# A change to a kernel

A Trainium2 kernel in raw Bass. Each change is traced through the code before it is run; then its result is given, and at the end why.

## The inputs

From the reference program:

~~~python
D_MODEL = 1024
BATCH = 1
SEQ = 1024
DEPTH = 2
GRID_W = 64
CTX_LEN = 256
N_EVEN = (DEPTH + 1) // 2
N_ODD = DEPTH // 2
D_FF = -(-(8 * D_MODEL) // (3 * 256)) * 256
NORM_EPS = 1e-6
D_HY = D_MODEL // 2
HY_ORDER = 2
HY_SHORT = 3
HY_EMB = 33
HY_BANDS = (HY_EMB - 1) // 2
HY_FILTER_ORDER = 64
HY_FAST_DECAY = 0.3
HY_SLOW_DECAY = 1.5
HY_TARGET = 1e-2
MLA_HEADS = 8
MLA_NOPE = 64
MLA_ROPE = 32
MLA_V = 64
MLA_Q_RANK = 384
MLA_KV_RANK = 256
MLA_SCALE = (MLA_NOPE + MLA_ROPE) ** -0.5
ROPE_AXIS = MLA_ROPE // 2
ROPE_BASE = 10000.0
Q_BLOCK = 128
EVEN_IN = (HY_ORDER + 1) * D_HY + MLA_Q_RANK + MLA_KV_RANK + MLA_ROPE
EVEN_MIX = D_HY + MLA_HEADS * MLA_V
D_RNN = 1280
RG_BLOCKS = 10
RG_BW = D_RNN // RG_BLOCKS
RG_CONV = 4
RG_C = 8.0
kernel_name = 'hybrid_hyena_mla_rglru_flow_block'
~~~

The reference program's inputs, by name, type and shape:

~~~text
x: float32 [1, 1024, 1024]
c: float32 [1, 1024]
ctx: float32 [1, 256, 1024]
c_ctx: float32 [1024]
ada_w: float32 [2, 1024, 6144]
ada_b: float32 [2, 6144]
norm1_g: float32 [2, 1024]
norm2_g: float32 [2, 1024]
ffn_w_in: float32 [2, 1024, 5632]
ffn_w_out: float32 [2, 2816, 1024]
ev_w_in: float32 [1, 1024, 2208]
hy_short_w: float32 [1, 3, 1536]
hy_short_b: float32 [1, 1536]
hy_w1: float32 [1, 33, 64]
hy_b1: float32 [1, 64]
hy_w2: float32 [1, 64, 64]
hy_b2: float32 [1, 64]
hy_w3: float32 [1, 64, 1024]
hy_freq: float32 [1, 64]
hy_bias: float32 [1, 2, 512]
mla_q_norm_g: float32 [1, 384]
mla_w_uq: float32 [1, 384, 768]
mla_kv_norm_g: float32 [1, 256]
mla_w_ukv: float32 [1, 256, 1024]
mla_qk_g_q: float32 [1, 96]
mla_qk_g_k: float32 [1, 96]
ev_w_out: float32 [1, 1024, 1024]
rg_w_in: float32 [1, 1024, 2560]
rg_conv_w: float32 [1, 4, 1280]
rg_conv_b: float32 [1, 1280]
rg_w_a: float32 [1, 2, 10, 128, 128]
rg_b_a: float32 [1, 2, 1280]
rg_w_x: float32 [1, 2, 10, 128, 128]
rg_b_x: float32 [1, 2, 1280]
rg_lambda: float32 [1, 2, 1280]
rg_w_out: float32 [1, 1280, 1024]
~~~

## The kernel

This version passes the check below. Parts that the changes do not touch are left out, as marked.

~~~python
import math
from contextlib import ExitStack, contextmanager
import numpy as np
import concourse.bass as bass
from concourse import mybir
F32 = mybir.dt.float32
F32R = mybir.dt.float32r
ACT = mybir.ActivationFunctionType
ALU = mybir.AluOpType
AX_X = mybir.AxisListType.X
P = 128
D = 1024
KT = D // P
LAT, CTX = 1024, 256
T = LAT + CTX
NT = T // P
# ... lines 17 to 20 left out
GROUPS = HT // HG
D_HY = 512
CT = D_HY // P
Q_RANK, KV_RANK, ROPE = 384, 256, 32
NOPE, VD, HEADS = 64, 64, 8
QD = NOPE + ROPE
LT = (Q_RANK + KV_RANK) // P
MLA_SCALE = QD ** -0.5
D_RNN = 1280
RT = D_RNN // P
HID_F = 64
EMB = 33
GRID_W = 64
BANK = 512
CHUNKS = {T: [(0, 512), (512, 512), (1024, 256)], LAT: [(0, 512), (512, 512)]}
N_LAT, R_LAT, M_LAT = 1536, 12, 8
N_CTX, R_CTX, M_CTX = 384, 3, 2
ORDER_LAT = [0, 6, 1, 2, 3, 4, 5]
ORDER_CTX = [0, 4]
# ... lines 40 to 53 left out
WS = KT * P
W0 = SS0 + T
S0 = W0 + 2 * WS
X0 = S0 + 4 * WS
H0 = X0 + KT * T
R0 = H0 + 2 * KT * T
END = (229368 - BASE) // 32 * 8
ATT0 = END - 4 * T
# ... lines 62 to 68 stand in the diff
    _at += -(-_len // 8) * 8
assert _at <= SS0
class Phase:
    def __init__(self, name, pairs, uses):
        self.name, self.pairs, self.uses = name, pairs, uses
# ... lines 74 to 84 left out
class Steps:
    def __init__(self, eng, sem):
        self.eng, self.sem, self.n, self.extra = eng, sem, 0, 0
    def __call__(self, ins, lag=0):
        self.n += 1
        ins.then_inc(self.sem, 1)
# ... lines 91 to 96 left out
        before = self.n
# ... lines 98 to 102 left out
class Kernel:
    def __init__(self, nc, ctx, dram):
        self.nc, self.ctx, self.d, self.placed = nc, ctx, dram, {}
        self.bank = ctx.enter_context(nc.psum_tensor("bank", [P, 8, BANK], F32))
        self.acc = [self.bank[:, 3 * s:3 * s + 3, :].rearrange("p b n -> p (b n)") for s in range(2)]
        self.w = [self.at(f"w_raw{s}", W0 + s * WS, [P, WS]) for s in range(2)]
        self.w_hi = [self.at(f"w_hi{s}", S0 + 2 * s * WS, [P, WS], F32R) for s in range(2)]
        self.w_lo = [self.at(f"w_lo{s}", S0 + (2 * s + 1) * WS, [P, WS], F32R) for s in range(2)]
        self.x = self.at("x", X0, [P, KT, T])
        self.h_hi = self.at("h_hi", H0, [P, KT, T], F32R)
        self.h_lo = self.at("h_lo", H0 + KT * T, [P, KT, T], F32R)
        self.ss = self.at("ss", SS0, [P, T])
        self.c = c = {name: self.at("c_" + name, at, [P, n]) for name, (at, n) in CONSTS.items()}
        self.ident, self.ones, self.mods, self.coef = c["ident"], c["ones"], c["mods"], c["coef"]
        self.gains, self.ada_b, self.cc, self.silu_c = c["gains"], c["ada_b"], c["cc"], c["silu_c"]
        self.hy_w, self.hy_b, self.hy_bias, self.mlp = c["hy_w"], c["hy_b"], c["hy_bias"], c["mlp"]
        self.g_lat, self.stat, self.rstd = c["g_lat"], c["stat"], c["rstd"]
        self.rg_w, self.rg_b, self.rg_ba = c["rg_w"], c["rg_b"], c["rg_ba"]
        self.rg_lam, self.rg_sp = c["rg_lam"], c["rg_sp"]
        self.w_full = [self.sem(f"weights_landed{s}") for s in range(2)]
        self.split_hi = [self.sem(f"weights_hi{s}") for s in range(2)]
        self.split_lo = [self.sem(f"weights_lo{s}") for s in range(2)]
        self.half_done, self.hi_ready, self.h_mid = self.sem("half_done"), self.sem("hi_ready"), self.sem("h_mid")
        self.acc_full = [self.sem(f"sums_ready{s}") for s in range(2)]
        self.acc_free = [self.sem(f"sums_read{s}") for s in range(2)]
        self.stat_full, self.ms_ready, self.sd_ready = self.sem("stat_full"), self.sem("ms_ready"), self.sem("sd_ready")
        self.rstd_ready, self.bc_full, self.rr_ready = self.sem("rstd_ready"), self.sem("bc_full"), self.sem("rr_ready")
        self.xr_ready, self.h_ready = self.sem("xr_ready"), self.sem("h_ready")
        self.x_new, self.sq_ready, self.ss_done = self.sem("x_new"), self.sem("sq_ready"), self.sem("ss_done")
        self.sqs = 0
    def at(self, name, word, shape, dt=F32):
        key = (word, tuple(shape), str(dt))
        if key not in self.placed:
            self.placed[key] = self.nc.alloc_sbuf_tensor_at(name, shape, dt, offset=BASE + 4 * word)
        return self.placed[key]
    def sem(self, name):
        return self.ctx.enter_context(self.nc.semaphore(name))
# ... lines 140 to 159 left out
def product(k, e, s, out, kt, rhs, tokens, at=0, stride=P, first=True, last=True, ready=None, base=0):
    for kk in range(kt):
# ... lines 162 to 165 left out
        passes = ((k.w_hi[s], hi), (k.w_hi[s], lo), (k.w_lo[s], hi))
# ... lines 167 to 176 left out
    for kk, s in FIRST_ORDER:
# ... lines 178 to 181 left out
        passes = ((k.w_hi[s], hi), (k.w_hi[s], lo), (k.w_lo[s], hi))
# ... lines 183 to 191 left out
    product(k, e, s, k.acc[s], KT, rhs, tokens, ready=ready, base=base).then_inc(k.acc_full[s], 1)
NORM_TILES = [NT, NT, NT, LAT // P]
class Norm:
    def __init__(self, k, n):
        self.n, self.tiles = n, NORM_TILES[n]
        self.tokens = self.tiles * P
        self.chunks = CHUNKS[self.tokens]
        self.rr = k.at(f"rr{n}", R0 + T, [P, T])
        self.xr = k.at(f"xr{n}", R0 + 2 * T, [P, 2, T])
        self.bcs = sum(len(CHUNKS[t * P]) for t in NORM_TILES[:n])
        self.h_base = n * KT
    def tensor(self, k, e):
        if k.sqs:
            e.wait_ge(k.ss_done, k.sqs)
        for j in range(self.tiles):
            mm = e.matmul(k.bank[:, 6, j:j + 1], k.ss[:, j * P:(j + 1) * P], k.ones[:, 0:1], start=True, stop=True)
        mm.then_inc(k.stat_full, 1)
        e.wait_ge(k.rstd_ready, self.n + 1)
        for c, (c0, n) in enumerate(self.chunks):
            if c == 2:
                e.wait_ge(k.rr_ready, self.bcs + 1)
            for j in range(c0 // P, (c0 + n) // P):
                at = j * P - c0
                mm = e.matmul(k.bank[:, 7 - c % 2, at:at + P], k.rstd[:, j:j + 1].to_broadcast([P, P]), k.ident[:, :],
                              start=True, stop=True)
            mm.then_inc(k.bc_full, 1)
    def vector(self, k, e):
        t = self.tiles
        e.wait_ge(k.stat_full, self.n + 1)
        e.tensor_scalar(k.stat[:, 0:t], k.bank[:, 6, 0:t], 1.0 / D, EPS, ALU.mult, ALU.add).then_inc(k.ms_ready, 1)
        e.wait_ge(k.sd_ready, self.n + 1)
        e.reciprocal(k.rstd[:, 0:t], k.stat[:, 0:t]).then_inc(k.rstd_ready, 1)
        e.wait_ge(k.rr_ready, self.bcs + len(self.chunks))
        def low(kk):
            e.wait_ge(k.hi_ready, self.h_base + kk + 1)
            e.tensor_tensor(k.h_lo[:, kk, 0:self.tokens], self.xr[:, kk % 2, 0:self.tokens],
                            k.h_hi[:, kk, 0:self.tokens].bitcast(F32), ALU.subtract).then_inc(k.h_ready, 1)
        for kk in range(KT):
# ... lines 230 to 236 left out
    def scalar(self, k, e):
# ... lines 238 to 240 left out
        for c, (c0, m) in enumerate(self.chunks):
            e.wait_ge(k.bc_full, self.bcs + c + 1)
            e.activation(self.rr[:, c0:c0 + m], k.bank[:, 7 - c % 2, 0:m], ACT.Copy).then_inc(k.rr_ready, 1)
        for kk in range(KT):
            e.wait_ge(k.xr_ready, self.h_base + kk + 1)
            for who, (c0, c1) in enumerate(((0, LAT), (LAT, T))[:1 + (self.tokens > LAT)]):
                at = (n * 2 + who) * 2 * KT + kk
                half = self.xr[:, kk % 2, c0:c1]
                ins = e.activation(half, half, ACT.Identity, scale=k.coef_a(n, who, kk), bias=k.coef_b(n, who, kk))
            ins.then_inc(k.h_mid, 1)
            e.wait_ge(k.h_mid, self.h_base + kk + 1)
            e.activation(k.h_hi[:, kk, 0:self.tokens], self.xr[:, kk % 2, 0:self.tokens], ACT.Copy
                         ).then_inc(k.hi_ready, 1)
ADA_M = 3
ADA_LOADS = 2 * 48 // ADA_M
class Stream:
    def __init__(self, k):
        words = KT * ADA_M * P
        assert H0 + 30080 + ADA_M * P <= END - words and words <= 4 * WS
        self.w = [k.at(f"ada_w{s}", at, [P, KT, ADA_M * P]) for s, at in enumerate((S0, END - words))]
        self.full = [k.sem(f"ada_landed{s}") for s in range(2)]
        self.sums = [k.sem(f"ada_sums{s}") for s in range(2)]
        self.read = [k.sem(f"ada_read{s}") for s in range(2)]
# ... lines 264 to 270 stand in the diff
        for s in range(2):
            e.dma_start(self.w[s][:, :, :], k.d["ada_w"][s]).then_inc(self.full[s], 16)
        with e.Fori(0, ADA_LOADS // 2 - 1) as i:
            for s in range(2):
                e.wait_ge(self.sums[s], i + 1)
                e.dma_start(self.w[s][:, :, :], k.d["ada_w"][i * 2 + (s + 2)]).then_inc(self.full[s], 16)
    def products(self, k, e, count):
        with e.Fori(0, count) as n:
            i = n + self.made
# ... lines 280 to 294 stand in the diff
        with e.Fori(0, count) as n:
# ... lines 296 to 302 stand in the diff
                             ).then_inc(self.stored[s], 1)
        self.copied += count
    def coefficients(self, k, e, steps):
# ... lines 306 to 308 left out
        bias = k.ada_b[:, :].unsqueeze(2).to_broadcast([P, 96, 2])
        steps(e.tensor_tensor(mods, mods, bias, ALU.add))
        for n in range(4):
            gain = k.gains[:, n * KT:(n + 1) * KT]
            for who in range(2):
                shift = mods[:, 24 * n:24 * n + 8, who]
                scale = mods[:, 24 * n + 8:24 * n + 16, who]
# ... lines 316 to 319 left out
def butterfly_lat(e, steps, x, y, t):
    def add(o, a, b, lag=0):
# ... lines 322 to 326 left out
    def scale(o, a, c, lag=0):
# ... lines 328 to 360 left out
SPREAD_LAT = {0: (0,), 6: (1,), 1: (2, 3), 2: (4, 5), 3: (6, 7), 4: (8, 9), 5: (10, 11)}
SPREAD_CTX = {0: (0,), 4: (2, 3)}
# ... lines 363 to 381 left out
def prologue(k):
# ... lines 383 to 395 left out
    names = ["gains", "ada_b", "hy_w", "hy_b", "hy_bias", "g_lat", "rg_w", "rg_b", "rg_ba", "ones"]
    lam, sp = k.rg_lam, k.rg_sp
    x_landed, vectors_landed, others, win_landed, tab_landed = (k.sem(n) for n in (
        "x_landed", "vectors_landed", "constants_landed", "window_landed", "table_landed"))
# ... lines 400 to 403 left out
    C2 = float(np.float32(TWO_PI - C1))
    C3 = float(np.float32(TWO_PI - C1 - C2))
    MAGIC = 1.5 * 2.0 ** 23
    PI = float(np.nextafter(np.float32(math.pi), np.float32(0)))
# ... lines 408 to 414 stand in the diff
    with nc.Block() as block:
        @block.sync
        def _(e):
            e.dma_start(zin[0:EMB, :], d["filter_z"]).then_inc(landed, 16)
            e.dma_start(w12[0:EMB, 0:HID_F], d["hy_w1"]).then_inc(landed, 16)
            e.dma_start(w12[0:HID_F, HID_F:2 * HID_F], d["hy_w2"]).then_inc(landed, 16)
# ... lines 421 to 426 stand in the diff
            e.dma_start(k.x[:, :, :], d["x"]).then_inc(x_landed, 16)
            e.dma_start(tab[:, :], d["tab_f"]).then_inc(tab_landed, 16)
            for name in names:
# ... lines 430 to 434 left out
        def _(e):
            for s in range(2):
                e.sem_inc(k.acc_free[s], 1)
                e.sem_inc(k.acc_full[s], 1)
            e.wait_ge(landed, 64)
            for c, n in CHUNKS[T]:
                mm = e.matmul(k.acc[0][0:HID_F, c:c + n], w12[0:EMB, 0:HID_F], zin[0:EMB, c:c + n], start=True, stop=True)
            mm.then_inc(mm_full, 1)
            e.wait_ge(silu_ready, 1)
            e.wait_ge(ident_landed, 16)
            e.wait_ge(sin_ready, 1)
            for c, n in CHUNKS[T]:
                mm = e.matmul(k.acc[0][0:HID_F, c:c + n], w12[0:HID_F, HID_F:2 * HID_F], tmp[0:HID_F, c:c + n],
                              start=True, stop=True)
            mm.then_inc(mm_full, 1)
            e.wait_ge(sin_ready, 2)
            e.wait_ge(w3_landed, 16)
            for order in range(2):
# ... lines 453 to 461 left out
                for j in (2 * order, 2 * order + 1):
                    part = jobs[j][0]
                    e.wait_ge(xh_ready, j + 1)
                    residues, spread = (ORDER_LAT, SPREAD_LAT) if part == "lat" else (ORDER_CTX, SPREAD_CTX)
                    for pos, r in enumerate(residues):
# ... lines 467 to 470 left out
                        forward(e, k, tab, xh, r, spread[r], k.bank[:, b, :], k.bank[:, b + 1, :]).then_inc(spec_full, 1)
# ... lines 472 to 475 left out
        def _(e):
# ... lines 477 to 485 left out
            def reduce_angle(sums, n):
                rows = slice(0, HID_F)
# ... lines 488 to 494 left out
                e.tensor_scalar(arg[rows, :], arg[rows, :], PI, -PI, ALU.min, ALU.max).then_inc(arg_ready, 1)
# ... lines 496 to 498 left out
            for order in range(2):
                for t in range(NT):
                    g = order * NT + t
                    e.wait_ge(tile_full, g + 1)
                    e.tensor_tensor(hw[:, t, :], k.bank[:, 6 + g % 2, :], win[:, t, :], ALU.mult).then_inc(hw_ready, 1)
                e.wait_ge(hw_ready, (order + 1) * NT)
# ... lines 505 to 511 left out
                e.sem_inc(xh_ready, 1)
                e.wait_ge(spec_full, before[j + 1])
                butterfly_ctx(e, steps, hw[:, M_LAT:NT], xh)
                e.sem_inc(xh_ready, 1)
            e.wait_ge(others, 16 * len(names))
# ... lines 517 to 524 stand in the diff
            e.wait_ge(decay_steps, 2)
            e.activation(sp[:, 60:80], sp[:, 40:60], ACT.Ln).then_inc(acts, 1)
            for n in range(2):
# ... lines 528 to 534 left out
            for j, (part, order) in enumerate(jobs):
                if part == "lat":
# ... lines 537 to 539 left out
                for pos in range(npos[part]):
# ... lines 541 to 543 left out
                    e.activation(spec[:, 2 * pos:2 * pos + 2, :], k.bank[:, b:b + 2, :], ACT.Copy).then_inc(spec_read, 1)
                    if part == "lat" and pos in (2, 4):
                        ada.copy(k, e, 1)
                e.wait_ge(spec_read, before[j + 1])
                e.dma_start(d["spec_" + part][order], spec[:, 0:2 * npos[part], :]).then_inc(stored, 16)
            ada.copy(k, e, ADA_LOADS // 2 - ada.copied)
# ... lines 550 to 555 stand in the diff
            e.wait_ge(cleared, 1)
            for kk in range(KT):
                e.wait_ge(k.sq_ready, kk + 1)
# ... lines 559 to 561 left out
def even_in(k):
    nc, d, ph = k.nc, k.d, PH["ev_in"]
    norm = Norm(k, 0)
    lat = k.at("lat", R0, [P, LT, T])
    rope = k.at("rope", R0 + 6400, [P, T])
    uc = k.at("uc", R0 + 7680, [P, 2, T])
# ... lines 568 to 572 left out
    with nc.Block() as block:
# ... lines 574 to 584 left out
        def _(e):
# ... lines 586 to 588 left out
            def centres(i, s):
                e.wait_ge(k.acc_full[s], full(i + a0))
                e.wait_ge(uc_free, i * 2 + (s + 1))
                e.activation(uc[:, s, :], k.acc[s][:, 0:T], ACT.Identity, scale=taps[:, i * 2 + s, 1:2],
                             bias=k.hy_b[:, bass.ds(i * 2 + s, 1)]).then_inc(centre, 1)
# ... lines 594 to 597 left out
            for j in range(LT + 1):
# ... lines 599 to 602 left out
                if j < LT:
                    e.activation(lat[:, j, :], k.acc[s][:, 0:T], ACT.Copy).then_inc(k.acc_free[s], 1)
                else:
                    e.activation(rope[0:ROPE, :], k.acc[s][0:ROPE, 0:T], ACT.Copy).then_inc(k.acc_free[s], 1)
        @block.vector
        def _(e):
# ... lines 609 to 612 left out
            with steps.loop(HP, 6) as i:
                for s in range(2):
# ... lines 615 to 617 left out
                    for a, b in ((0, LAT), (LAT, T)):
                        for tap, lo, hi, sh in ((0, a + 1, b, -1), (2, a, b - 1, 1)):
                            ins = e.scalar_tensor_tensor(
# ... lines 621 to 648 left out
def latents(k):
# ... lines 650 to 652 left out
    kT = k.at("kT", X0, [P, HEADS, T])
    qT = k.at("qT", X0 + 10240, [P, HEADS, T])
# ... lines 655 to 663 left out
    at = R0 + 8000
# ... lines 665 to 679 left out
    sums, tr_full = k.sem("m_sums"), k.sem("m_tr")
# ... lines 681 to 687 left out
    with nc.Block() as block:
# ... lines 689 to 755 left out
        def _(e):
# ... lines 757 to 764 left out
            with steps.loop(NT // 2, 48) as i:
                for s in range(2):
                    q, kk_, kr = qb[:, s, :, :], kb[:, s, :, :], k.bank[:, 4 * s + 1, 384:384 + ROPE]
                    e.wait_ge(sums, i * 2 + (s + 1))
                    steps(e.tensor_scalar(st[:, 0:1], k.bank[:, 4 * s, 384:385], 1.0 / Q_RANK, EPS, ALU.mult, ALU.add))
                    e.tensor_scalar(st[:, 1:2], k.bank[:, 4 * s, 386:387], 1.0 / KV_RANK, EPS, ALU.mult, ALU.add).then_inc(ms, 1)
                    e.wait_ge(sd, i * 2 + (s + 1))
                    e.reciprocal(st[:, 4:6], st[:, 2:4]).then_inc(hss, 1)
# ... lines 773 to 794 left out
                    for x, out, tmp1, tmp2, n in ((q[:, :, NOPE:QD], q[:, :, NOPE:QD], t1[:, :, :], t2[:, :, :], HEADS),
# ... lines 796 to 799 left out
                        for a in range(2):
                            pick = lambda y, b: y.rearrange("p h (g c) -> p h g c", g=2)[:, :, :, 8 * b:8 * b + 8]
                            si = sin[:, tile, :].rearrange("p (g c) -> p g c", g=2)[:, :, 8 * a:8 * a + 8]
                            steps(e.tensor_tensor(pick(tmp2, a), pick(x, 1 - a),
                                                  si.unsqueeze(1).to_broadcast([P, n, 2, 8]), ALU.mult), 2 - 2 * a)
                        steps(e.tensor_tensor(out, tmp1, tmp2, ALU.add))
                    e.tensor_copy(kk_[:, :, NOPE:QD], kout[:, :, :].to_broadcast([P, HEADS, ROPE])).then_inc(tok, 1)
                for s in range(2):
                    e.wait_ge(tr_full, i * 2 + (s + 1))
                    e.tensor_copy(kT[0:QD, :, bass.ds(i * 256 + s * P, P)].rearrange("p (b h) c -> p b h c", b=2),
                                  k.bank[0:QD, 4 * s + 2:4 * s + 4, :].rearrange("p b (h c) -> p b h c", c=P)
                                  ).then_inc(freed[s], 1)
def attention(k):
    nc = k.nc
# ... lines 814 to 959 stand in the diff
    xh = [k.at(f"h_xh{h}", at + h * 14 * CH, [P, 14, CH]) for h in range(2)]
    yr = [k.at(f"h_yr{h}", at + h * 14 * CH, [P, 2, 1536]) for h in range(2)]
# ... lines 962 to 965 left out
    cv = [k.at(f"h_cv{h}", at + 26624 + h * M_LAT * CH, [P, 2, LAT]) for h in range(2)]
    z = k.at("h_z", R0, [P, CT, T])
    ti = k.at("h_ti", R0 + 5120, [P, TAB])
    assert R0 + 5120 + TAB <= ATT0 and at + 30720 == R0
    tf = k.at("h_tf", S0, [P, TAB])
    t = [k.at(f"h_t{n}", S0 + TAB + n * CH, [P, CH]) for n in range(4)]
# ... lines 972 to 978 left out
    spread = {"lat": SPREAD_LAT, "ctx": SPREAD_CTX}
# ... lines 980 to 988 left out
    sums = lambda h: k.bank[:, 4 * h:4 * h + 3, :].rearrange("p b n -> p (b n)")
    with nc.Block() as block:
        @block.sync
        def _(e):
# ... lines 993 to 995 left out
            for j, (part, order) in enumerate(JOBS):
                if j:
                    e.wait_ge(sp_read, pb[2 * j])
                e.dma_start(spec[:, 0:2 * len(resid[part]), :], d["spec_" + part][order]).then_inc(spec_in, 16)
# ... lines 1000 to 1005 left out
        def _(e):
            e.wait_ge(landed, 48)
            for pair in pairs:
                for j, part, order, h in pair:
# ... lines 1010 to 1012 left out
                    for m in range(blocks[part]):
                        for c in range(2):
                            tok = tok0[part] + m * P
                            tr = e.transpose(k.bank[:, 4 * h + m // 2, m % 2 * CH + c * P:m % 2 * CH + (c + 1) * P],
# ... lines 1017 to 1027 left out
                for j, part, order, h in pair:
                    e.wait_ge(sp_read, pb[j + 1])
                    for c in range(2):
# ... lines 1031 to 1033 left out
                        for pos, r in enumerate(resid[part]):
                            o = yo[part][r]
                            mm = inverse(e, ti, ys[h], r, pos, c, out[:, o:o + (P if r in (0, 6) else 2 * P)])
# ... lines 1037 to 1151 left out
        ins = e.scalar_tensor_tensor(out=k.x[:, m, a:b], in0=k.acc[s][:, a:b], scalar=gate(m, n),
                                     in1=old[:, m, a:b], op0=ALU.mult, op1=ALU.add)
# ... lines 1154 to 1175 left out
    attT = k.at("attT", ATT0, [P, 4, T])
    sq = k.at("sq_ev", R0 + CT * T, [P, 2, T])
    source = lambda kk: z[:, kk, :] if kk < CT else attT[:, kk - CT, :]
    rows = gate_rows(k, 0, 2)
# ... lines 1180 to 1231 left out
    rows = gate_rows(k, layer, 5)
    half = KT // 2
    in_at = lambda g: (g * 3 + (w0 - 1), g * 6 + (a0 - 4))
    out_at = lambda g: (g * 3 + (w0 + 4), g * 6 + (a0 + 4))
    end = GROUPS - 1
# ... lines 1237 to 1356 left out
    bias = k.rg_ba[:, :].rearrange("p (n g) -> p n g", g=4)
# ... lines 1358 to 1493 left out
    rows = gate_rows(k, 1, 2)
    half = RT // 2
# ... lines 1496 to 1569 left out
    return tuple(np.concatenate(x, axis=1).astype(np.float32) for x in (fwd, inv))
def _filter_constants():
    zs, wins = [], []
    for length, n in ((LAT, N_LAT), (CTX, N_CTX)):
        kk = np.arange(length, dtype=np.float32)
# ... lines 1575 to 1578 left out
        half = length // 2
# ... lines 1580 to 1582 left out
    return (np.ascontiguousarray(np.concatenate(zs, axis=1), dtype=np.float32),
            np.ascontiguousarray(np.concatenate(wins, axis=1), dtype=np.float32))
def _rope_tables():
    row = np.repeat(np.arange(LAT // GRID_W, dtype=np.float32), GRID_W)
# ... lines 1587 to 1596 left out
def _tiles(w, m=P):
    kk, mm = w.shape
# ... lines 1599 to 1609 left out
def layout(inp):
# ... lines 1611 to 1621 left out
    ri = a["rg_w_in"][0].reshape(KT, P, 2, RT, P)
    ri = ri[:, :, ::-1].transpose(3, 2, 1, 0, 4).reshape(RT, 2, P, WS)
# ... lines 1624 to 1636 left out
    o["w_ukv"] = np.ascontiguousarray(a["mla_w_ukv"][0].reshape(2, P, -1).transpose(1, 0, 2))
    o["gq"] = np.ascontiguousarray(np.broadcast_to(a["mla_qk_g_q"][0], (P, QD)))
    o["gk"] = np.ascontiguousarray(np.broadcast_to(a["mla_qk_g_k"][0], (P, QD)))
    o["rg_w"] = np.ascontiguousarray(a["rg_conv_w"][0].T.reshape(RT, P, 4).transpose(1, 0, 2).reshape(P, 40))
    o["rg_b"] = _columns(a["rg_conv_b"][0])
    gw = np.stack([a["rg_w_a"][0], a["rg_w_x"][0]], axis=1)
    o["rg_gw"] = np.ascontiguousarray(gw.transpose(2, 3, 0, 1, 4)).reshape(RT, P, 4, P)
    gb = np.stack([a["rg_b_a"][0], a["rg_b_x"][0]], axis=1).reshape(2, 2, RT, P)
    o["rg_ba"] = np.ascontiguousarray(gb.transpose(3, 2, 0, 1)).reshape(P, 40)
    o["rg_lam"] = np.ascontiguousarray(a["rg_lambda"][0].reshape(2, RT, P).transpose(2, 1, 0)).reshape(P, 20)
    o["tab_f"], o["tab_i"] = _tables()
# ... lines 1648 to 1653 stand in the diff
    dram = {n: nc.dram_tensor("in_" + n, v.shape, mybir.dt.from_np(v.dtype), kind="ExternalInput").ap()
            for n, v in arrays.items()}
    dram["u"] = nc.dram_tensor("u_scratch", (12, P, T), F32, kind="Internal").ap()
    dram["x_kept"] = nc.dram_tensor("x_kept", (P, KT, LAT), F32, kind="Internal").ap()
    dram["spec_lat"] = nc.dram_tensor("spec_lat", (2, P, 14, D_HY), F32, kind="Internal").ap()
    dram["spec_ctx"] = nc.dram_tensor("spec_ctx", (2, P, 4, D_HY), F32, kind="Internal").ap()
    dram["out"] = nc.dram_tensor("out_0", (P, KT, LAT), F32, kind="ExternalOutput").ap()
# ... lines 1661 to 1670 left out
~~~

## The check

Each version is built for the chip and then run in the instruction-level simulator with its race detector on. The run must end, and the outputs must be finite and agree with the reference within bounds. A version can fail by a data race, a semaphore race, a deadlock, NaN or inf, wrong values, a read of memory that it has not written, or a refusal by the build. The simulator fills memory that was never written with NaN and refuses most reads of bytes that still belong to an earlier tile.

## Change 1, to the kernel above

~~~diff
--- before.py
+++ after.py
@@ -62,7 +62,7 @@
 CONSTS = {}
 _at = C0
 for _name, _len in (("ident", P), ("ones", P), ("mods", 2 * 96), ("coef", 4 * 32), ("gains", 4 * KT), ("ada_b", 2 * 48),
-                    ("hy_w", 12 * 3), ("hy_b", 12), ("hy_bias", 8), ("mlp", 3), ("cc", 16), ("silu_c", 16),
+                    ("hy_w", 12 * 3), ("hy_b", 12), ("hy_bias", 8), ("mlp", 3), ("cc", 16), ("silu_c", KT * 32), ("pick", 2),
                     ("g_lat", 5), ("rg_w", 40), ("rg_b", 10), ("rg_ba", 40), ("rg_lam", 20), ("rg_sp", 80),
                     ("stat", 16), ("rstd", 16)):
     CONSTS[_name] = (_at, _len)
@@ -264,7 +264,8 @@
         self.stored = [k.sem(f"ada_stored{s}") for s in range(2)]
         self.columns = [k.sem(f"ada_columns{s}") for s in range(2)]
         self.row = [k.at(f"ada_row{s}", H0 + 28544 + s * ADA_M * P, [P, ADA_M * P]) for s in range(2)]
-        self.out = [k.bank[0:2, 4 + s, 0:ADA_M * P] for s in range(2)]
+        self.group = [[k.bank[32 * j:32 * j + 32, 4 + s, 0:ADA_M * P] for j in range(4)] for s in range(2)]
+        self.out = [k.bank[:, 4 + s, 0:ADA_M * P] for s in range(2)]
         self.turned = [k.bank[:, 4 + s, ADA_M * P:ADA_M * (P + 2)] for s in range(2)]
         self.made = self.copied = 0
     def load(self, k, e):
@@ -280,15 +281,17 @@
             for s in range(2):
                 e.wait_ge(self.full[s], i * 16 + 16)
                 e.wait_ge(self.stored[s], i + 1)
-                for kk in range(KT):
-                    mm = e.matmul(self.out[s], k.silu_c[:, 2 * kk:2 * kk + 2], self.w[s][:, kk, :],
-                                  start=(kk == 0), stop=(kk == KT - 1))
+                for half in range(2):
+                    for j in range(4):
+                        kk = 4 * half + j
+                        mm = e.matmul(self.group[s][j], k.silu_c[:, 32 * kk:32 * kk + 32], self.w[s][:, kk, :],
+                                      start=(half == 0), stop=(half == 1))
                 mm.then_inc(self.sums[s], 1)
             for s in range(2):
                 e.wait_ge(self.read[s], i + 1)
                 for m in range(ADA_M):
-                    tr = e.matmul(self.turned[s][:, 2 * m:2 * m + 2], self.row[s][0:2, m * P:(m + 1) * P],
-                                  k.ident[0:2, 0:2], start=True, stop=True)
+                    tr = e.matmul(self.turned[s][:, 2 * m:2 * m + 2], self.row[s][:, m * P:(m + 1) * P],
+                                  k.c["pick"][:, :], start=True, stop=True)
                 tr.then_inc(self.columns[s], 1)
         self.made += count
     def copy(self, k, e, count):
@@ -296,7 +299,7 @@
             i = n + self.copied
             for s in range(2):
                 e.wait_ge(self.sums[s], i + 1)
-                e.activation(self.row[s][0:2, :], self.out[s], ACT.Copy).then_inc(self.read[s], 1)
+                e.activation(self.row[s][:, :], self.out[s], ACT.Copy).then_inc(self.read[s], 1)
             for s in range(2):
                 e.wait_ge(self.columns[s], i + 1)
                 e.activation(k.mods[:, bass.ds(i * (4 * ADA_M) + 2 * ADA_M * s, 2 * ADA_M)], self.turned[s], ACT.Copy
@@ -408,7 +411,7 @@
     landed, w3_landed, mm_full, arg_ready = k.sem("f_landed"), k.sem("f_w3_landed"), k.sem("f_sums"), k.sem("f_arg")
     sin_ready, steps_sem, tile_full, hw_ready = k.sem("f_sin"), k.sem("f_steps"), k.sem("f_tile"), k.sem("f_hw")
     xh_ready, spec_full, spec_read, stored = k.sem("f_xh"), k.sem("f_spec"), k.sem("f_spec_read"), k.sem("f_stored")
-    silu_ready, ident_landed = k.sem("silu_ready"), k.sem("ident_landed")
+    silu_ready, ident_landed, padded = k.sem("silu_ready"), k.sem("ident_landed"), k.sem("silu_padded")
     npos = {"lat": len(ORDER_LAT), "ctx": len(ORDER_CTX)}
     jobs = [("lat", 0), ("ctx", 0), ("lat", 1), ("ctx", 1)]
     before = [sum(npos[p] for p, _ in jobs[:j]) for j in range(5)]
@@ -421,6 +424,7 @@
             e.dma_start(k.mlp[0:HID_F, :], d["mlp"]).then_inc(landed, 16)
             e.dma_start(k.cc[:, :], d["cc"]).then_inc(vectors_landed, 16)
             e.dma_start(lam[:, :], d["rg_lam"]).then_inc(vectors_landed, 16)
+            e.dma_start(k.c["pick"][:, :], d["pick"]).then_inc(vectors_landed, 16)
             e.dma_start(w3[0:HID_F, :], d["hy_w3"]).then_inc(w3_landed, 16)
             e.dma_start(k.ident[:, :], d["ident"]).then_inc(ident_landed, 16)
             e.dma_start(win[:, :, :], d["window"]).then_inc(win_landed, 16)
@@ -517,8 +521,10 @@
             ada.coefficients(k, e, steps)
         @block.scalar
         def _(e):
-            e.wait_ge(vectors_landed, 32)
-            e.activation(k.silu_c[:, :], k.cc[:, :], ACT.Silu).then_inc(silu_ready, 1)
+            e.wait_ge(vectors_landed, 48)
+            e.wait_ge(padded, 1)
+            e.activation(k.silu_c[:, :].rearrange("p (k w) -> p k w", w=32)[:, :, 0:2],
+                         k.cc[:, :].rearrange("p (k w) -> p k w", w=2), ACT.Silu).then_inc(silu_ready, 1)
             e.activation(sp[:, 0:20], lam[:, :], ACT.Abs).then_inc(acts, 1)
             e.wait_ge(acts, 1)
             e.activation(sp[:, 20:40], sp[:, 0:20], ACT.Exp, scale=-1.0).then_inc(acts, 1)
@@ -550,6 +556,7 @@
             e.wait_ge(stored, 64)
         @block.gpsimd
         def _(e):
+            e.memset(k.silu_c[:, :], 0.0).then_inc(padded, 1)
             for s in range(2):
                 e.sem_inc(ada.stored[s], 1)
             e.memset(k.ss[:, :], 0.0).then_inc(cleared, 1)
@@ -814,146 +821,248 @@
     kT = k.at("kT", X0, [P, HEADS, T])
     qT = k.at("qT", X0 + 10240, [P, HEADS, T])
     v = k.at("v", X0 + 20480, [P, NT, HEADS * VD])
-    att = k.at("att_tok", X0 + 25600, [P, NT, HEADS * VD])
-    assert X0 + 30720 == R0 and R0 + 7712 <= ATT0
-    p = k.at("probs", R0, [P, 2, T])
-    pT = k.at("probsT", R0 + 2560, [P, 2, NT, P])
-    qcur = k.at("qcur", R0 + 5120, [P, 2, T])
-    mx = k.at("mx", R0 + 7680, [P, 2])
-    ng = k.at("ng", R0 + 7688, [P, 2])
-    rs = k.at("rs", R0 + 7696, [P, 2])
-    ri = k.at("ri", R0 + 7704, [P, 2])
+    at = X0 + 25600
+    k_hi, k_lo, q_hi, q_lo = ([k.at(f"a_{name}{n}", at + (4 * n + m) * T, [P, T], F32R) for n in range(2)]
+                              for m, name in enumerate(("khi", "klo", "qhi", "qlo")))
+    assert at + 8 * T == R0 + 5120
+    acc = k.at("a_psum", R0 + 5120, [P, 2, 2, BANK])
+    ctx_raw = k.at("a_ctx_raw", R0 + 7168, [P, CTX])
+    ctx_ri = k.at("a_ctx_ri", R0 + 7424, [P, CTX])
+    mx = k.at("a_mx", R0 + 7680, [P, 2, 16], F32R)
+    ident_r = k.at("a_ident", R0 + 7712, [P, P], F32R)
+    assert R0 + 7840 <= ATT0
+    DEPTH = 7
+    pT = k.at("probsT", S0, [P, DEPTH, BANK])
+    rs = k.at("a_rs", S0 + DEPTH * BANK, [P, BANK])
     attT = k.at("attT", ATT0, [P, 4, T])
-    q_ready, s_full, mx_ready, p_ready = k.sem("a_q"), k.sem("a_scores"), k.sem("a_max"), k.sem("a_p")
-    t_full, t_read, pv_full, pv_out = k.sem("a_t"), k.sem("a_t_read"), k.sem("a_pv"), k.sem("a_out")
-    max_made, inverse_ready = k.sem("a_max_made"), k.sem("a_inverse")
-    aT_full, aT_read = k.sem("a_aT"), k.sem("a_aT_read")
-    N = 2 * NT
-    TURNS = HEADS // 2
-    kinds = [(hp, j, NT, 0) if j < LAT // P else (hp, j, CTX // P, LAT) for hp in range(2) for j in range(NT)]
-    groups = lambda keys: [(g, min(4, keys - g)) for g in range(0, keys, 4)]
-    G = [sum(len(groups(kind[2])) for kind in kinds[:n]) for n in range(N + 1)]
-    assert N % 2 == 0 and G[N] % 2 == 0
-    class Turn:
-        def __init__(self, i):
-            self.i = i
-        def kind(self, n):
-            return kinds[n % N]
-        def head(self, n):
-            return self.i * 2 + (kinds[n % N][0] + 2 * (n // N))
-        def step(self, n):
-            return self.i * N + n
-        def group(self, n):
-            return self.i * G[N] + (G[n % N] + n // N * G[N])
-    def turns(e, body):
-        with e.Fori(0, TURNS - 1) as i:
-            body(Turn(i), False)
-        body(Turn(TURNS - 1), True)
-    flat = lambda n: k.acc[n % 2]
+    hi_ready, lo_ready, edges = k.sem("a_hi"), k.sem("a_lo"), k.sem("a_edges")
+    s_full, mx_done, slot_full, slot_read = k.sem("a_scores"), k.sem("a_max"), k.sem("a_slot"), k.sem("a_slot_read")
+    pv_done, ri_ready, att_done, sum_done = (k.sem("a_" + n) for n in ("pv", "ri", "att", "psum"))
+    UNITS, AHEAD, ADDS = 22, 4, 18
+    MAX_AT = [1, 2, 7, 8, 9, 11, 12, 13, 16, 17]
+    SPREAD_AT = [4, 10, 14, 16, 19]
+    SUMS_AT, REFILL_AT = 4, 16
+    total = HEADS * UNITS
+    unit_slot, row_slot, ctx_slot, sum_slot = {}, {}, {}, {}
+    def next_slot():
+        return len(unit_slot) + len(row_slot) + len(ctx_slot) + len(sum_slot)
+    def key_tile(at):
+        return at // 2 if at < 20 else at - 12
+    def queries(at):
+        return (at % 2 * BANK, BANK) if at < 20 else (LAT, CTX)
+    def slots(own_row, unit, sums, row, context):
+        for p in range(4):
+            own_row(0, p)
+        for u in range(AHEAD):
+            unit(u)
+        own_row(0, 4)
+        for u in range(total):
+            h, at = u // UNITS, u % UNITS
+            if u + AHEAD < total:
+                unit(u + AHEAD)
+            if h and at == SUMS_AT:
+                sums(h - 1)
+            if h + 1 < HEADS and at in SPREAD_AT:
+                row(h + 1, SPREAD_AT.index(at))
+            if at == UNITS - 1:
+                context(h)
+        sums(HEADS - 1)
+    slots(lambda h, p: row_slot.update({(h, p): next_slot()}), lambda u: unit_slot.update({u: next_slot()}),
+          lambda h: sum_slot.update({h: next_slot()}), lambda h, p: row_slot.update({(h, p): next_slot()}),
+          lambda h: ctx_slot.update({h: next_slot()}))
+    slot_bank = lambda n: 3 + n % 3
+    add_of = lambda u: u // UNITS * ADDS + max(0, u % UNITS - 2)
     with nc.Block() as block:
         @block.gpsimd
         def _(e):
-            for h in range(2):
-                e.tensor_copy(qcur[0:QD, h, :], qT[0:QD, h, :]).then_inc(q_ready, 1)
-            with e.Fori(0, TURNS - 1) as i:
-                for hp in range(2):
-                    e.wait_ge(s_full, i * N + (hp * NT + NT))
-                    e.tensor_copy(qcur[0:QD, hp, :], qT[0:QD, i * 2 + (hp + 2), :]).then_inc(q_ready, 1)
+            def high(h):
+                if h >= 2:
+                    e.wait_ge(slot_full, unit_slot[(h - 1) * UNITS - 1] + 1)
+                e.tensor_copy(k_hi[h % 2][0:QD, :], kT[0:QD, h, :]).then_inc(hi_ready, 1)
+                e.tensor_copy(q_hi[h % 2][0:QD, :], qT[0:QD, h, :]).then_inc(hi_ready, 1)
+            high(0)
+            e.tensor_copy(ident_r[:, :], k.ident[:, :]).then_inc(edges, 1)
+            high(1)
+            for h in range(HEADS):
+                for at in range(2, 20):
+                    u, n = h * UNITS + at, h * ADDS + at - 2
+                    part = acc[:, h % 2, at % 2, :]
+                    e.wait_ge(slot_read, unit_slot[u] + 1)
+                    if at < 4:
+                        if h >= 2:
+                            e.wait_ge(slot_full, sum_slot[h - 2] + 1)
+                        e.tensor_tensor(part, pT[:, (u - 2) % DEPTH, :], pT[:, u % DEPTH, :], ALU.add).then_inc(sum_done, 1)
+                    else:
+                        e.wait_ge(sum_done, n - 1)
+                        e.tensor_tensor(part, part, pT[:, u % DEPTH, :], ALU.add).then_inc(sum_done, 1)
+                    if at == REFILL_AT and h + 2 < HEADS:
+                        high(h + 2)
         @block.tensor
         def _(e):
-            e.sem_inc(pv_out, 2)
-            e.sem_inc(t_read, 2)
-            def scores(t, n, chunks):
-                hp, j, keys, k0 = t.kind(n)
-                if j == 0 and chunks[0] == 0:
-                    e.wait_ge(q_ready, t.head(n) + 1)
-                for c in chunks:
-                    m = min(BANK, keys * P - c * BANK)
-                    if m <= 0:
-                        continue
-                    mm = e.matmul(k.bank[:, 3 * (n % 2) + c, 0:m], qcur[0:QD, hp, j * P:(j + 1) * P],
-                                  kT[0:QD, t.head(n), k0 + c * BANK:k0 + c * BANK + m], start=True, stop=True)
-                    if c == (keys * P - 1) // BANK:
-                        mm.then_inc(s_full, 1)
-            def body(t, ends):
-                for n in range(N):
-                    hp, j, keys, k0 = t.kind(n)
-                    ahead = n + 2 < N or not ends
-                    e.wait_ge(p_ready, t.step(n) + 1)
-                    for g, (g0, m) in enumerate(groups(keys)):
-                        e.wait_ge(t_read, t.group(n) + (g + 1))
-                        if g < 2:
-                            e.wait_ge(pv_out, t.step(n) + (g + 1))
-                        for kt in range(g0, g0 + m):
-                            tr = e.transpose(k.bank[:, 6 + (G[n] + g) % 2, (kt - g0) * P:(kt - g0 + 1) * P],
-                                             p[:, n % 2, kt * P:(kt + 1) * P], k.ident[:, :])
-                        tr.then_inc(t_full, 1)
-                        if ahead:
-                            scores(t, n + 2, [g] if g < len(groups(keys)) - 1 else list(range(g, 3)))
-                    e.wait_ge(t_read, t.group(n) + (len(groups(keys)) + 2))
-                    for kt in range(keys):
-                        mm = e.matmul(k.bank[:, 6 + (G[n + 1] - 1) % 2, 256:256 + VD], pT[:, n % 2, kt, :],
-                                      v[:, k0 // P + kt, bass.ds(t.head(n) * VD, VD)],
-                                      start=(kt == 0), stop=(kt == keys - 1))
-                    mm.then_inc(pv_full, 1)
-            scores(Turn(0), 0, [0, 1, 2])
-            scores(Turn(0), 1, [0, 1, 2])
-            turns(e, body)
-            e.wait_ge(pv_out, 2 + N * TURNS)
-            for t in range(NT):
-                if t >= 8:
-                    e.wait_ge(aT_read, t - 7)
-                for f in range(4):
-                    tr = e.transpose(k.bank[:, t % 8, f * P:(f + 1) * P], att[:, t, f * P:(f + 1) * P], k.ident[:, :])
-                tr.then_inc(aT_full, 1)
+            def scores(h, j):
+                e.wait_ge(hi_ready, 2 * h + 2)
+                if h * NT + j:
+                    e.wait_ge(mx_done, h * NT + j)
+                q = q_hi[h % 2][0:QD, j * P:(j + 1) * P]
+                for c, m in CHUNKS[T] if j < 8 else [(LAT, CTX)]:
+                    out = c if j < 8 else 0
+                    mm = e.matmul(k.acc[0][:, out:out + m], q, k_hi[h % 2][0:QD, c:c + m], start=True, stop=True)
+                mm.then_inc(s_full, 1)
+            def free_slot(slot):
+                if slot >= 3:
+                    e.wait_ge(slot_read, slot - 2)
+                return k.bank[:, slot_bank(slot), :]
+            def spread(h, p):
+                e.wait_ge(mx_done, h * NT + 2 * p + 2)
+                out = free_slot(row_slot[h, p])
+                for n in range(2):
+                    j = 2 * p + n
+                    mm = e.matmul(out[:, n * P:(n + 1) * P], mx[:, h % 2, j:j + 1].to_broadcast([P, P]), ident_r[:, :],
+                                  start=True, stop=True)
+                mm.then_inc(slot_full, 1)
+            def transposed(u):
+                h, at = u // UNITS, u % UNITS
+                kt, (q0, m) = key_tile(at), queries(at)
+                e.wait_ge(lo_ready, 2 * h + 2)
+                e.wait_ge(slot_read, row_slot[h, 2 * (at % 2) + 1 if at < 20 else 4] + 1)
+                out = free_slot(unit_slot[u])
+                n = h % 2
+                passes = ((k_hi, q_hi), (k_hi, q_lo), (k_lo, q_hi))
+                for i, (a, b) in enumerate(passes):
+                    mm = e.matmul(out[:, 0:m], a[n][0:QD + 1, kt * P:(kt + 1) * P], b[n][0:QD + 1, q0:q0 + m],
+                                  start=(i == 0), stop=(i == 2))
+                mm.then_inc(slot_full, 1)
+            def values(h, kt):
+                if kt == 0 and h >= 2:
+                    e.wait_ge(att_done, 2 * (h - 2) + 1)
+                for c in range(2):
+                    u = h * UNITS + 2 * kt + c
+                    e.wait_ge(slot_read, unit_slot[u] + 1)
+                    mm = e.matmul(k.bank[64 * c:64 * c + 64, 6 + h % 2, :], v[:, kt, h * VD:(h + 1) * VD], pT[:, u % DEPTH, :],
+                                  start=(kt == 0), stop=(kt == NT - 1))
+                mm.then_inc(pv_done, 1)
+            def context(h):
+                u = h * UNITS + 20
+                e.wait_ge(slot_read, unit_slot[u + 1] + 1)
+                out = free_slot(ctx_slot[h])
+                for n in range(2):
+                    probs = pT[:, (u + n) % DEPTH, 0:CTX]
+                    e.matmul(out[0:64, 0:CTX], v[:, 8 + n, h * VD:(h + 1) * VD], probs, start=(n == 0), stop=(n == 1))
+                    mm = e.matmul(out[64:128, 0:CTX], k.ones[:, 0:64], probs, start=(n == 0), stop=(n == 1))
+                mm.then_inc(slot_full, 1)
+            def row_sums(h):
+                e.wait_ge(sum_done, (h + 1) * ADDS)
+                out = free_slot(sum_slot[h])
+                for c in range(2):
+                    mm = e.matmul(out[64 * c:64 * c + 64, :], k.ones[:, 0:64], acc[:, h % 2, c, :], start=True, stop=True)
+                mm.then_inc(slot_full, 1)
+            for j in range(8):
+                scores(0, j)
+            e.wait_ge(edges, 7)
+            for p in range(4):
+                spread(0, p)
+            for u in range(AHEAD):
+                transposed(u)
+            for j in (8, 9):
+                scores(0, j)
+            spread(0, 4)
+            for u in range(total):
+                h, at = u // UNITS, u % UNITS
+                if u + AHEAD < total:
+                    transposed(u + AHEAD)
+                if h + 1 < HEADS and at in MAX_AT:
+                    scores(h + 1, MAX_AT.index(at))
+                if h and at == SUMS_AT:
+                    row_sums(h - 1)
+                if h + 1 < HEADS and at in SPREAD_AT:
+                    spread(h + 1, SPREAD_AT.index(at))
+                if at < 20 and at % 2:
+                    values(h, at // 2)
+                if at == UNITS - 1:
+                    context(h)
+            row_sums(HEADS - 1)
         @block.vector
         def _(e):
-            def maximum(t, n):
-                keys = t.kind(n)[2]
-                e.wait_ge(s_full, t.step(n) + 1)
-                e.reduce_max(mx[:, n % 2:n % 2 + 1], flat(n)[:, 0:keys * P], AX_X).then_inc(max_made, 1)
-                e.wait_ge(max_made, t.step(n) + 1)
-                e.tensor_scalar(ng[:, n % 2:n % 2 + 1], mx[:, n % 2:n % 2 + 1], -MLA_SCALE, None,
-                                ALU.mult).then_inc(mx_ready, 1)
-            def body(t, ends):
-                for n in range(N):
-                    hp, j, keys, k0 = t.kind(n)
-                    if n + 2 < N or not ends:
-                        maximum(t, n + 2)
-                    e.wait_ge(p_ready, t.step(n) + 1)
-                    e.reciprocal(ri[:, n % 2:n % 2 + 1], rs[:, n % 2:n % 2 + 1]).then_inc(inverse_ready, 1)
-                    e.wait_ge(inverse_ready, t.step(n) + 3)
-                    e.wait_ge(pv_full, t.step(n) + 1)
-                    e.tensor_scalar(att[:, j, bass.ds(t.head(n) * VD, VD)], k.bank[:, 6 + (G[n + 1] - 1) % 2, 256:256 + VD],
-                                    ri[:, n % 2:n % 2 + 1], None, ALU.mult).then_inc(pv_out, 1)
-            e.sem_inc(inverse_ready, 2)
-            maximum(Turn(0), 0)
-            maximum(Turn(0), 1)
-            turns(e, body)
+            def low(h):
+                e.wait_ge(hi_ready, 2 * h + 1)
+                e.tensor_tensor(k_lo[h % 2][0:QD, :], kT[0:QD, h, :], k_hi[h % 2][0:QD, :].bitcast(F32), ALU.subtract
+                                ).then_inc(lo_ready, 1)
+                e.wait_ge(hi_ready, 2 * h + 2)
+                e.tensor_tensor(q_lo[h % 2][0:QD, :], qT[0:QD, h, :], q_hi[h % 2][0:QD, :].bitcast(F32), ALU.subtract
+                                ).then_inc(lo_ready, 1)
+            def maxima(h, first, end):
+                for j in range(first, end):
+                    e.wait_ge(s_full, h * NT + j + 1)
+                    e.reduce_max(mx[:, h % 2, j:j + 1], k.acc[0][:, 0:T if j < 8 else CTX], AX_X).then_inc(mx_done, 1)
+            def normalise(h):
+                own = slice(64 * (h % 2), 64 * (h % 2) + 64)
+                e.wait_ge(slot_read, sum_slot[h] + 1)
+                e.reciprocal(rs[:, :], rs[:, :]).then_inc(ri_ready, 1)
+                e.wait_ge(ri_ready, 2 * h + 1)
+                e.wait_ge(pv_done, (h + 1) * NT)
+                for c in range(2):
+                    rows = slice(64 * c, 64 * c + 64)
+                    ins = e.tensor_tensor(attT[own, h // 2, c * BANK:(c + 1) * BANK], k.bank[rows, 6 + h % 2, :], rs[rows, :],
+                                          ALU.mult)
+                ins.then_inc(att_done, 1)
+            def normalise_ctx(h):
+                own = slice(64 * (h % 2), 64 * (h % 2) + 64)
+                e.wait_ge(slot_read, ctx_slot[h] + 1)
+                e.reciprocal(ctx_ri[0:64, :], ctx_raw[64:128, :]).then_inc(ri_ready, 1)
+                e.wait_ge(ri_ready, 2 * h + 2)
+                e.tensor_tensor(attT[own, h // 2, LAT:T], ctx_raw[0:64, :], ctx_ri[0:64, :], ALU.mult).then_inc(att_done, 1)
+            for n in range(2):
+                e.memset(k_hi[n][96:97, :].bitcast(F32), 1.0).then_inc(edges, 1)
+                e.memset(k_lo[n][96:97, :].bitcast(F32), 0.0).then_inc(edges, 1)
+                e.memset(q_lo[n][96:97, :].bitcast(F32), 0.0).then_inc(edges, 1)
+            low(0)
+            maxima(0, 0, NT)
+            for h in range(HEADS):
+                more = h + 1 < HEADS
+                if more:
+                    low(h + 1)
+                    maxima(h + 1, 0, 2)
+                if h:
+                    normalise(h - 1)
+                if more:
+                    maxima(h + 1, 2, 8)
+                if h:
+                    normalise_ctx(h - 1)
+                if more:
+                    maxima(h + 1, 8, NT)
+            normalise(HEADS - 1)
+            normalise_ctx(HEADS - 1)
         @block.scalar
         def _(e):
-            def exps(t, n):
-                keys = t.kind(n)[2]
-                e.wait_ge(mx_ready, t.step(n) + 1)
-                e.wait_ge(inverse_ready, t.step(n) + 1)
-                e.activation(p[:, n % 2, 0:keys * P], flat(n)[:, 0:keys * P], ACT.Exp, bias=ng[:, n % 2:n % 2 + 1],
-                             scale=MLA_SCALE, accum_out=rs[:, n % 2:n % 2 + 1]).then_inc(p_ready, 1)
-            def body(t, ends):
-                for n in range(N):
-                    keys = t.kind(n)[2]
-                    if n + 1 < N or not ends:
-                        exps(t, n + 1)
-                    e.wait_ge(pv_out, t.step(n) + 1)
-                    for g, (g0, m) in enumerate(groups(keys)):
-                        e.wait_ge(t_full, t.group(n) + (g + 1))
-                        e.activation(pT[:, n % 2, g0:g0 + m, :].rearrange("p a b -> p (a b)"),
-                                     k.bank[:, 6 + (G[n] + g) % 2, 0:m * P], ACT.Copy).then_inc(t_read, 1)
-            exps(Turn(0), 0)
-            turns(e, body)
-            for t in range(NT):
-                e.wait_ge(aT_full, t + 1)
-                e.activation(attT[:, :, t * P:(t + 1) * P], k.bank[:, t % 8, :].rearrange("p (f c) -> p f c", c=P),
-                             ACT.Copy).then_inc(aT_read, 1)
+            def row(h, p):
+                slot = row_slot[h, p]
+                e.wait_ge(slot_full, slot + 1)
+                e.activation(q_hi[h % 2][96:97, 256 * p:256 * (p + 1)], k.bank[96:97, slot_bank(slot), 0:256], ACT.Copy,
+                             scale=-1.0).then_inc(slot_read, 1)
+            def exps(u):
+                slot, (q0, m) = unit_slot[u], queries(u % UNITS)
+                e.wait_ge(slot_full, slot + 1)
+                old = u - DEPTH
+                if old >= 0 and old % UNITS < 20:
+                    e.wait_ge(pv_done, old // UNITS * NT + old % UNITS // 2 + 1)
+                    e.wait_ge(sum_done, add_of(old) + 1)
+                elif old >= 0:
+                    e.wait_ge(slot_full, ctx_slot[old // UNITS] + 1)
+                e.activation(pT[:, u % DEPTH, 0:m], k.bank[:, slot_bank(slot), 0:m], ACT.Exp, scale=MLA_SCALE
+                             ).then_inc(slot_read, 1)
+            def context(h):
+                slot = ctx_slot[h]
+                e.wait_ge(slot_full, slot + 1)
+                if h:
+                    e.wait_ge(att_done, 2 * h)
+                e.activation(ctx_raw[:, :], k.bank[:, slot_bank(slot), 0:CTX], ACT.Copy).then_inc(slot_read, 1)
+            def row_sums(h):
+                slot = sum_slot[h]
+                e.wait_ge(slot_full, slot + 1)
+                if h:
+                    e.wait_ge(att_done, 2 * h - 1)
+                e.activation(rs[:, :], k.bank[:, slot_bank(slot), :], ACT.Copy).then_inc(slot_read, 1)
+            slots(row, exps, row_sums, row, context)
 def hyena(k):
     nc, d = k.nc, k.d
     at, CH = X0, D_HY // 2
@@ -1648,6 +1757,7 @@
     o["filter_z"], o["window"] = _filter_constants()
     o["cos"], o["sin"] = _rope_tables()
     o["ident"] = np.eye(P, dtype=np.float32)
+    o["pick"] = np.ascontiguousarray(np.tile(np.eye(32, 2, dtype=np.float32), (4, 1)))
     o["ones"] = np.ones((P, P), np.float32)
     return o
 def build(nc, arrays):
~~~

### Trace

**Step 1. The hunks in order.**
- CONSTS: `silu_c` 16 to `KT * 32` = 256 words, new `pick` of 2.
- Stream: `group[s][j]` at partitions 32j of bank 4+s; `out[s]` takes all 128 partitions.
- products: eight matmuls in two halves; the turn contracts over `row[s][:, ...]` with `pick`.
- copy: all 128 rows.
- prologue: semaphore `padded`, load of `pick`, wait 48, strided Silu, gpsimd memset.
- attention: rewritten. Banks 0-2 hold scores, 3-5 rotating slots, 6-7 value sums. pT has depth 7; eleven semaphores.
- layout: `o["pick"]`.

**Step 2. Space.** The rounded constants sum to 1296 words, against 1048 before. C0 and SS0 are left out, so `assert _at <= SS0` cannot be evaluated. In attention, `at + 8T` = X0+25600+10240 = R0+5120, as asserted. acc ends at R0+7168, ctx_raw at 7424, ctx_ri at 7680, mx at 7712 and ident_r at 7840. pT takes 3584 words and rs 512, so S0+4096 = X0 exactly. None of these overlap each other or kT, qT, v.

**Step 3. Are the stream sums right?** Group j takes kk=j with start, then kk=4+j. Each group writes its own quadrant, and the Trainium skill's PSUM page states that a first matmul clears bits only in the bank and quadrants it writes. The four open groups therefore do not disturb one another. Columns 2..31 of each stationary are zero by `e.memset(k.silu_c[:, :], 0.0)`, and the Silu waits `padded` 1. Rows 32j and 32j+1 hold partial sums; pick has ones at (32j, 0) and (32j+1, 1), so the turn adds the four. Silu waits 48, covering all three DMAs on `vectors_landed`; PE reaches pick only after ACT's `read`. This part holds on the printed lines. The placements of the prologue's other tensors, which may use row's partitions 2..127 at H0+28544, are not printed.

**Step 4. Do the slot orders match?** `slots`: rows 0-3 of head 0 are slots 0-3, units 0-3 are 4-7, row 4 is 8, then per u: unit u+4, sums at 4, row, context. PE issues spread, transposed, row_sums and context in the same order. ACT runs `slots` itself and increments slot_read once per slot. `free_slot` waits `slot - 2`, meaning slot-3 in the same bank has been read. For slot 7 that is 5, i.e. exps(1)'s slot 5 is not required, only slot 4, which shares bank 4. Matched.

**Step 5. Maxima and edges.** scores(h, j) waits mx_done h*10+j, so banks 0-2 are free. Spread p needs maxima through 2p+1; positions 4, 10, 14, 16, 19 follow scores at 2, 8, 11, 13, 17. Edges: six memsets and ident_r make 7, the awaited count. Row 96 gets ones in k_hi, zeros in both lo tensors, and minus the maximum in q_hi. Unit at=0 waits row 1, at=1 row 3, at=20 row 4. That supplies every query's shift.

**Step 6. Refill of the split tensors.** high(2) comes after head 0's add at 16 and waits on slot_full of unit 21. PE issues unit 21 at u=17; its bank needs unit 19 read, and of gpsimd's adds exps(19) needs none past that of unit 12. No cycle. low(2) follows hi_ready 5, hence follows the last PE read of k_lo[0]. ACT's row write follows slot_full of its own later slot.

**Step 7. Value and sum banks.** values(h, 0) waits att_done 2(h-2)+1, which is normalise(h-2). rs is overwritten after att_done 2h-1, ctx_raw after 2h. acc[h%2] is reused after slot_full of sum_slot[h-2]. PE's two 64-row outputs occupy different quadrants. The DVE product takes one PSUM input; the context product takes two SBUF inputs both starting at partition 0.

**Step 8. Reuse of pT: who reads each tile?** PE values reads units 2kt and 2kt+1. Gpsimd reads through:

`e.tensor_tensor(part, pT[:, (u - 2) % DEPTH, :], pT[:, u % DEPTH, :], ALU.add)` for at 2 and 3.

Add 0 (at=2) reads units 0 and 2. Add 1 (at=3) reads units 1 and 3. Add 2 (at=4) reads unit 4, and so on to add 17 for unit 19.

The writer waits `sum_done >= add_of(old) + 1`, with `add_of = u // UNITS * ADDS + max(0, u % UNITS - 2)`.
- exps(7), old 0: add_of 0, wait 1. Add 0 is the reader, correct.
- exps(8), old 1: max(0, -1) = 0, wait 1. The reader is add 1, which needs 2.
- exps(9), old 2: wait 1, correct.
- exps(10), old 3: wait 2, correct.
- exps(26), old 19: add 17, wait 18, correct.

So exps(8) writes pT slot 1 while add 1 may still read it.

**Step 9. Does anything else order add 1 before exps(8)?** exps(8) also waits pv_done 1, which covers PE's values(0, 0), and slot_full of unit 8. PE issues transposed(8) at the start of u=4. Before it PE has waited lo_ready 2, hi_ready up to 4 (high(0) and high(1), both before any add), mx_done, edges and slot_read. ACT's own slot_read does not depend on gpsimd beyond sum_done 1, from exps(7). PE's first wait on sum_done is row_sums(0), at u=26. DVE never waits sum_done. Gpsimd's wait on slot_read for unit 3 bounds only the start of add 1, not its end. No path closes the question.

A middle head repeats it: h=3, unit 67 goes into pT[4], unit 74 reuses pT[4] and waits sum_done 55, while the reader is add index 55, needing 56. The last head, units 155 and 162, waits 127 where 128 is needed.

**Step 10. Remaining places.** The context tiles' old wait is slot_full of ctx_slot, which is right. Units at 20 and 21 have no gpsimd reader. `memset` through `.bitcast(F32)` into F32R tensors and `reduce_max` into an F32R `mx` are possible build objections; the Trainium skill does not say they are refused.

**Step 11. Weighing.** The missing order between gpsimd's add at=3 and ACT's exponential seven units after at=1 exists in every head, whatever the usual timing. A detector that asks for an ordering is expected to report it. Values would probably survive, since five ACT units normally separate the two. The build objections are only possible. The forecast is a data race on `probsT`.

Verdict before the run: it fails with a data race (chance of passing: 10 in 100).

### Result

The version failed with a data race.

~~~text
RaceCondition: Single-core race (core 0)
WRITE(probsT_2287) without proper synchronization with prior op READ(probsT_2287) which is Pool instruction #54, but this WRITE is only synchronized with Pool instructions through #53.
Prior Instruction I-2301 :  PL TensorTensor wait:S[a_slot_read]>=8 out=[dt.float32@a_psum_2282_set+512:[[2048, 128], [1, 512]]] in=[dt.float32@probsT_2287_set+512:[[3584, 128], [1, 512]], dt.float32@probsT_2287_set+1536:[[3584, 128], [1, 512]]] op=AluOpType.add  update:S[a_psum]++1
Current Instruction I-5046 : ACT Activation wait:S[a_psum]>=1 out=[dt.float32@probsT_2287_set+512:[[3584, 128], [1, 512]]] in=[dt.float32@bank_set+2048:[[4096, 128], [1, 512]], 0, 0.10206207261596575, 0] func=ActivationFunctionType.Exp  update:S[a_slot_read]++1
~~~

## Trying a fix

Step 8 found it: Pool #54, waiting `a_slot_read` 8, is head 0's add 1; the ACT write to `probsT` offset 512 is `exps(8)`, whose `a_psum` wait of 1 reaches #53. `add_of` must give 1 for position 1, mending every head at once.

~~~diff
--- before.py
+++ after.py
@@ -872,5 +872,5 @@
           lambda h: ctx_slot.update({h: next_slot()}))
     slot_bank = lambda n: 3 + n % 3
-    add_of = lambda u: u // UNITS * ADDS + max(0, u % UNITS - 2)
+    add_of = lambda u: u // UNITS * ADDS + max(u % UNITS % 2, u % UNITS - 2)
     with nc.Block() as block:
         @block.gpsimd
~~~

Positions 0 to 3 now give adds 0, 1, 0, 1, and later positions keep at - 2, so `exps(8)` waits for 2. Add 1 needs only unit 3 read and, from head 2, an older sum slot filled, so no cycle arises. No space changes. What remains is a fault that the first stop hid, in later heads or in the values; the other printed reuse waits hold, so passing is likely. Chance of passing: 83 in 100.

The patched version passed the check.

The pass confirms the cause and the new index: position 1 now waits for the second add, and the other positions keep their counts. The patch cures the fault in all eight heads and adds no order beyond the missing one. It gives up only the overlap in which the write could pass that add. No other printed place shows the slip. The patched version was not run on a chip.

## Why change 1 failed

A tile may be rewritten only when its last reader on each engine is ordered before the write, by the awaited count or by another path; the message and the code give the rule. Before the change only PE read `pT`, and ACT's copy waited on `pv_out`, which followed those products. The Trainium skill's overview says that engines synchronise only through semaphores, so on a chip a late Pool add could sum overwritten probabilities (not run).

The trace in hindsight. The forecast was right. Step 8 decided it by listing the reader of each `pT` tile against `add_of`; step 9 ruled out another ordering path.

Step 11 counts loosely in "five ACT units normally separate the two": between `exps(3)`, which releases the add, and `exps(8)` stand four units, `exps(4)` to `exps(7)`, and one other activation, `row(0, 4)` in head 0 and the `context` of the head before in a later head.

The patched version shows that this check accepts the F32R writes that step 10 doubted, the space left open in step 2, and the users of `row` in step 3. The last two had rested on lines left out; the F32R doubt had rested on what the build accepts.

To carry over. When a rotating buffer's reuse wait is computed from a formula with a clamp, list for the first few tiles which instruction of each engine reads each one last and compare that instruction's count with the awaited value, above all where one instruction reads two tiles.
